# Suffix sums of the prompt stick-breaking attention moved from fp32 matmuls to pairs of float32r matmuls on a high and a low part

A Trainium2 kernel in raw Bass, reviewed for correctness before it was run.

## The reference

~~~python
import math
import jax
import jax.numpy as jnp
from jax import lax
import numpy as np
D_MODEL = 1024
BATCH = 1
SEQ = 512
DEPTH = 1
DEC_BATCH = 8
DEC_SEQ = 4
PAST_LEN = 2048
PAGE_SIZE = 128
HEAD_DIM = 64
H_SB = 8
H_DIL = 8
D_SB = H_SB * HEAD_DIM
D_DIL = H_DIL * HEAD_DIM
DIL_CONFIGS = ((128, 1), (512, 4), (2048, 16))
DIL_SPAN = 128
WIN_MAX = 2048
Q_BLOCK = 128
ROPE_THETA = 10000.0
SB_BIAS_INIT = -6.0
PEER_HEADS = 8
PEER_NKEYS = 128
PEER_N = PEER_NKEYS * PEER_NKEYS
PEER_DKEY = 256
PEER_TOPK = 16
PEER_TOKEN_BLOCK = 256
DN_ALPHA = (2.0 * DEPTH) ** 0.25
DN_BETA = (8.0 * DEPTH) ** -0.25
LN_EPS = 1e-5
kernel_name = 'hybrid_stickbreak_dilated_peer_step'
def layer_norm(x, g, b):
    xf = x.astype(jnp.float32)
    mu = jnp.mean(xf, axis=-1, keepdims=True)
    var = jnp.mean(jnp.square(xf - mu), axis=-1, keepdims=True)
    y = (xf - mu) * lax.rsqrt(var + LN_EPS)
    return (y * g.astype(jnp.float32) + b.astype(jnp.float32)).astype(x.dtype)
def rope(x, pos):
    half = HEAD_DIM // 2
    inv = ROPE_THETA ** (-jnp.arange(half, dtype=jnp.float32) / half)
    ang = pos.astype(jnp.float32)[:, None] * inv[None, :]
    cos = jnp.cos(ang)[:, None, :]
    sin = jnp.sin(ang)[:, None, :]
    xf = x.astype(jnp.float32)
    x1, x2 = xf[..., :half], xf[..., half:]
    return jnp.concatenate([x1 * cos - x2 * sin, x2 * cos + x1 * sin], axis=-1).astype(x.dtype)
def split_projections(h, w_in):
    p = h @ w_in
    cuts = [D_SB, 2 * D_SB, 3 * D_SB, 3 * D_SB + D_DIL, 3 * D_SB + 2 * D_DIL]
    parts = jnp.split(p, cuts, axis=-1)
    lead = h.shape[:-1]
    heads = (H_SB, H_SB, H_SB, H_DIL, H_DIL, H_DIL)
    return [pp.reshape(lead + (nh, HEAD_DIM)) for pp, nh in zip(parts, heads)]
def stick_breaking_weights(z, mask):
    log_keep = jnp.where(mask, jax.nn.log_sigmoid(-z), 0.0)
    later = lax.cumsum(log_keep, axis=z.ndim - 1, reverse=True) - log_keep
    return jnp.where(mask, jnp.exp(jax.nn.log_sigmoid(z) + later), 0.0)
def sb_prompt(q, k, v, bias):
    B, S, H, Dh = q.shape
    nb = S // Q_BLOCK
    qb = q.reshape(B, nb, Q_BLOCK, H, Dh).transpose(1, 0, 2, 3, 4)
    kpos = jnp.arange(S)
    scale = HEAD_DIM ** -0.5
    b = bias.astype(jnp.float32)[:, None, None]
    def block(args):
        qi, bi = args
        z = jnp.einsum('bqhd,bkhd->bhqk', qi, k, preferred_element_type=jnp.float32) * scale + b
        qpos = bi * Q_BLOCK + jnp.arange(Q_BLOCK)
        mask = kpos[None, :] < qpos[:, None]
        w = stick_breaking_weights(z, mask)
        return jnp.einsum('bhqk,bkhd->bqhd', w.astype(v.dtype), v)
    o = lax.map(block, (qb, jnp.arange(nb)))
    return o.transpose(1, 0, 2, 3, 4).reshape(B, S, H, Dh)
def sb_sample(q, k_new, v_new, k_past, v_past, bias):
    P = k_past.shape[1]
    T = q.shape[1]
    scale = HEAD_DIM ** -0.5
    z_past = jnp.einsum('bthd,bkhd->bhtk', q, k_past, preferred_element_type=jnp.float32)
    z_new = jnp.einsum('bthd,bkhd->bhtk', q, k_new, preferred_element_type=jnp.float32)
    z = jnp.concatenate([z_past, z_new], axis=-1) * scale + bias.astype(jnp.float32)[:, None, None]
    mask = jnp.concatenate([jnp.ones((T, P), bool),
                            jnp.arange(T)[None, :] < jnp.arange(T)[:, None]], axis=-1)
    w = stick_breaking_weights(z, mask).astype(v_new.dtype)
    return (jnp.einsum('bhtk,bkhd->bthd', w[..., :P], v_past)
            + jnp.einsum('bhtk,bkhd->bthd', w[..., P:], v_new))
def dilated_band(q, k, v, dil):
    B, S, H, Dh = q.shape
    L = S // dil
    N = B * dil
    def to_sub(x):
        return x.reshape(B, L, dil, H, Dh).transpose(0, 2, 1, 3, 4).reshape(N, L, H, Dh)
    qs, ks, vs = to_sub(q), to_sub(k), to_sub(v)
    nb = -(-L // Q_BLOCK)
    Lp = nb * Q_BLOCK
    pad_tail = Lp - L
    qs = jnp.pad(qs, ((0, 0), (0, pad_tail), (0, 0), (0, 0)))
    ks = jnp.pad(ks, ((0, 0), (Q_BLOCK, pad_tail), (0, 0), (0, 0)))
    vs = jnp.pad(vs, ((0, 0), (Q_BLOCK, pad_tail), (0, 0), (0, 0)))
    qb = qs.reshape(N, nb, Q_BLOCK, H, Dh)
    kb = ks.reshape(N, nb + 1, Q_BLOCK, H, Dh)
    vb = vs.reshape(N, nb + 1, Q_BLOCK, H, Dh)
    kband = jnp.concatenate([kb[:, :-1], kb[:, 1:]], axis=2)
    vband = jnp.concatenate([vb[:, :-1], vb[:, 1:]], axis=2)
    z = jnp.einsum('nbqhd,nbkhd->nbhqk', qb, kband,
                   preferred_element_type=jnp.float32) * (HEAD_DIM ** -0.5)
    qi = jnp.arange(Q_BLOCK)[:, None]
    kj = jnp.arange(2 * Q_BLOCK)[None, :]
    dist = Q_BLOCK + qi - kj
    blk = jnp.arange(nb)[:, None, None]
    valid = (dist >= 0) & (dist <= DIL_SPAN) & ((blk > 0) | (kj >= Q_BLOCK))
    z = jnp.where(valid[None, :, None], z, -jnp.inf)
    lse = jax.nn.logsumexp(z, axis=-1)
    p = jnp.exp(z - lse[..., None]).astype(v.dtype)
    o = jnp.einsum('nbhqk,nbkhd->nbqhd', p, vband).reshape(N, Lp, H, Dh)[:, :L]
    lse = lse.transpose(0, 1, 3, 2).reshape(N, Lp, H)[:, :L]
    o = o.reshape(B, dil, L, H, Dh).transpose(0, 2, 1, 3, 4).reshape(B, S, H, Dh)
    lse = lse.reshape(B, dil, L, H).transpose(0, 2, 1, 3).reshape(B, S, H)
    return o, lse
def dilated_sample(q, kc, vc, n_buf):
    DB, T, H, Dh = q.shape
    steps = jnp.arange(DIL_SPAN + 1)
    outs, lses = [], []
    for _, dil in DIL_CONFIGS:
        idx = n_buf + jnp.arange(T)[:, None] - dil * steps[None, :]
        valid = idx >= 0
        flat = jnp.clip(idx, 0).reshape(-1)
        kg = jnp.take(kc, flat, axis=1).reshape(DB, T, DIL_SPAN + 1, H, Dh)
        vg = jnp.take(vc, flat, axis=1).reshape(DB, T, DIL_SPAN + 1, H, Dh)
        z = jnp.einsum('bthd,btjhd->bhtj', q, kg,
                       preferred_element_type=jnp.float32) * (HEAD_DIM ** -0.5)
        z = jnp.where(valid[None, None], z, -jnp.inf)
        lse = jax.nn.logsumexp(z, axis=-1)
        p = jnp.exp(z - lse[..., None]).astype(vc.dtype)
        outs.append(jnp.einsum('bhtj,btjhd->bthd', p, vg))
        lses.append(lse.transpose(0, 2, 1))
    return outs, lses
def merge_by_denominator(outs, lses):
    w = jax.nn.softmax(jnp.stack(lses, axis=0), axis=0)
    o = jnp.einsum('cbsh,cbshd->bshd', w, jnp.stack(outs, axis=0).astype(jnp.float32))
    return o.astype(outs[0].dtype)
def peer_ffn(x, wq, subkeys, u_tab, v_tab):
    n = x.shape[0]
    nb = -(-n // PEER_TOKEN_BLOCK)
    xb = jnp.pad(x, ((0, nb * PEER_TOKEN_BLOCK - n), (0, 0))).reshape(nb, PEER_TOKEN_BLOCK, D_MODEL)
    K = PEER_TOPK
    def block(xi):
        q = (xi @ wq).reshape(PEER_TOKEN_BLOCK, PEER_HEADS, 2, PEER_DKEY // 2)
        s = jnp.einsum('nhcd,ckd->nhck', q, subkeys, preferred_element_type=jnp.float32)
        sv, si = lax.top_k(s, K)
        cand = (sv[:, :, 0, :, None] + sv[:, :, 1, None, :]).reshape(PEER_TOKEN_BLOCK, PEER_HEADS, K * K)
        cid = (si[:, :, 0, :, None] * PEER_NKEYS + si[:, :, 1, None, :]).reshape(PEER_TOKEN_BLOCK, PEER_HEADS, K * K)
        top_s, pos = lax.top_k(cand, K)
        eid = jnp.take_along_axis(cid, pos, axis=-1)
        g = jax.nn.softmax(top_s, axis=-1)
        hpre = jnp.einsum('nd,nhkd->nhk', xi, u_tab[eid], preferred_element_type=jnp.float32)
        a = (jax.nn.gelu(hpre, approximate=False) * g).astype(xi.dtype)
        return jnp.einsum('nhk,nhkd->nd', a, v_tab[eid])
    return lax.map(block, xb).reshape(nb * PEER_TOKEN_BLOCK, D_MODEL)[:n]
def finish_layer(x, o_sb, o_dil, w_out, ln1_g, ln1_b, peer_wq, peer_subkeys, peer_u, peer_v, ln2_g, ln2_b):
    lead = x.shape[:-1]
    mixed = jnp.concatenate([o_sb.reshape(lead + (D_SB,)), o_dil.reshape(lead + (D_DIL,))], axis=-1) @ w_out
    h1 = layer_norm(DN_ALPHA * x + mixed, ln1_g, ln1_b)
    f = peer_ffn(h1.reshape(-1, D_MODEL), peer_wq, peer_subkeys, peer_u, peer_v).reshape(h1.shape)
    return layer_norm(DN_ALPHA * h1 + f, ln2_g, ln2_b)
def setup_inputs(seed: int = 0) -> dict:
    key = jax.random.key(seed)
    ks = jax.random.split(key, 20)
    n_pages = PAST_LEN // PAGE_SIZE
    n_used = DEC_BATCH * n_pages
    n_pool = n_used + n_used // 4
    page_table = jax.random.permutation(ks[0], n_pool)[:n_used].reshape(DEC_BATCH, n_pages).astype(jnp.int32)
    n_buf = min(WIN_MAX, PAST_LEN)
    d_in = 3 * D_SB + 3 * D_DIL
    col_scale = jnp.concatenate([jnp.ones((2 * D_SB,)), jnp.full((D_SB,), DN_BETA),
                                 jnp.ones((2 * D_DIL,)), jnp.full((D_DIL,), DN_BETA)])
    w_in = jax.random.normal(ks[1], (D_MODEL, d_in), jnp.float32) * (D_MODEL ** -0.5) * col_scale[None, :]
    w_out = jax.random.normal(ks[2], (D_SB + D_DIL, D_MODEL), jnp.float32) * ((D_SB + D_DIL) ** -0.5) * DN_BETA
    return {
        'x_prompt': jax.random.normal(ks[3], (BATCH, SEQ, D_MODEL), jnp.float32),
        'x_sample': jax.random.normal(ks[4], (DEC_BATCH, DEC_SEQ, D_MODEL), jnp.float32),
        'cache_k_sb': jax.random.normal(ks[5], (n_pool, PAGE_SIZE, H_SB, HEAD_DIM), jnp.float32),
        'cache_v_sb': jax.random.normal(ks[6], (n_pool, PAGE_SIZE, H_SB, HEAD_DIM), jnp.float32) * DN_BETA,
        'page_table': page_table,
        'state_k_win': jax.random.normal(ks[7], (DEC_BATCH, n_buf, H_DIL, HEAD_DIM), jnp.float32),
        'state_v_win': jax.random.normal(ks[8], (DEC_BATCH, n_buf, H_DIL, HEAD_DIM), jnp.float32) * DN_BETA,
        'w_in': w_in,
        'w_out': w_out,
        'sb_logit_bias': SB_BIAS_INIT + 0.1 * jax.random.normal(ks[17], (H_SB,), jnp.float32),
        'ln1_g': 1.0 + 0.02 * jax.random.normal(ks[9], (D_MODEL,), jnp.float32),
        'ln1_b': 0.02 * jax.random.normal(ks[10], (D_MODEL,), jnp.float32),
        'peer_wq': jax.random.normal(ks[11], (D_MODEL, PEER_HEADS * PEER_DKEY), jnp.float32) * (D_MODEL ** -0.5),
        'peer_subkeys': jax.random.normal(ks[12], (2, PEER_NKEYS, PEER_DKEY // 2), jnp.float32) * ((PEER_DKEY // 2) ** -0.5),
        'peer_u': jax.random.normal(ks[13], (PEER_N, D_MODEL), jnp.float32) * (D_MODEL ** -0.5),
        'peer_v': jax.random.normal(ks[14], (PEER_N, D_MODEL), jnp.float32) * DN_BETA,
        'ln2_g': 1.0 + 0.02 * jax.random.normal(ks[15], (D_MODEL,), jnp.float32),
        'ln2_b': 0.02 * jax.random.normal(ks[16], (D_MODEL,), jnp.float32),
    }
def reference(x_prompt, x_sample, cache_k_sb, cache_v_sb, page_table, state_k_win, state_v_win,
              w_in, w_out, sb_logit_bias, ln1_g, ln1_b, peer_wq, peer_subkeys, peer_u, peer_v, ln2_g, ln2_b):
    B, S, _ = x_prompt.shape
    DB, T, _ = x_sample.shape
    n_pages = page_table.shape[1]
    past_len = n_pages * PAGE_SIZE
    n_buf = state_k_win.shape[1]
    qa, ka, va, qd, kd, vd = split_projections(x_prompt, w_in)
    pos_p = jnp.arange(S)
    qd = rope(qd, pos_p)
    kd = rope(kd, pos_p)
    o_sb_p = sb_prompt(qa, ka, va, sb_logit_bias)
    outs_p, lses_p = [], []
    for _, dil in DIL_CONFIGS:
        o, l = dilated_band(qd, kd, vd, dil)
        outs_p.append(o)
        lses_p.append(l)
    o_dil_p = merge_by_denominator(outs_p, lses_p)
    y_prompt = finish_layer(x_prompt, o_sb_p, o_dil_p, w_out, ln1_g, ln1_b,
                            peer_wq, peer_subkeys, peer_u, peer_v, ln2_g, ln2_b)
    keep_p = min(WIN_MAX, S)
    qa_s, ka_s, va_s, qd_s, kd_s, vd_s = split_projections(x_sample, w_in)
    pos_s = past_len + jnp.arange(T)
    qd_s = rope(qd_s, pos_s)
    kd_s = rope(kd_s, pos_s)
    k_past = jnp.take(cache_k_sb, page_table, axis=0).reshape(DB, past_len, H_SB, HEAD_DIM)
    v_past = jnp.take(cache_v_sb, page_table, axis=0).reshape(DB, past_len, H_SB, HEAD_DIM)
    o_sb_s = sb_sample(qa_s, ka_s, va_s, k_past, v_past, sb_logit_bias)
    kc = jnp.concatenate([state_k_win, kd_s], axis=1)
    vc = jnp.concatenate([state_v_win, vd_s], axis=1)
    outs_s, lses_s = dilated_sample(qd_s, kc, vc, n_buf)
    o_dil_s = merge_by_denominator(outs_s, lses_s)
    y_sample = finish_layer(x_sample, o_sb_s, o_dil_s, w_out, ln1_g, ln1_b,
                            peer_wq, peer_subkeys, peer_u, peer_v, ln2_g, ln2_b)
    keep_s = min(WIN_MAX, n_buf + T)
    return (y_prompt, y_sample,
            ka.reshape(B, S // PAGE_SIZE, PAGE_SIZE, H_SB, HEAD_DIM),
            va.reshape(B, S // PAGE_SIZE, PAGE_SIZE, H_SB, HEAD_DIM),
            ka_s, va_s,
            kd[:, S - keep_p:], vd[:, S - keep_p:],
            kc[:, n_buf + T - keep_s:], vc[:, n_buf + T - keep_s:])
_drawn_inputs = setup_inputs
def setup_inputs(seed=0):
    import zlib
    import numpy as np
    out = dict(_drawn_inputs(seed))
    spreads = {}
    factors = {'sb_logit_bias': 8.0, 'ln2_g': 2.86, 'ln2_b': 2.857}
    for name, (base, spread) in spreads.items():
        noise = np.random.default_rng([zlib.crc32(name.encode()), seed]).standard_normal(out[name].shape)
        drawn = base * np.exp(spread * noise) if base else spread * noise
        out[name] = jnp.asarray(drawn.astype(out[name].dtype))
    for name, factor in factors.items():
        out[name] = (out[name] * factor).astype(out[name].dtype)
    return out
~~~

## The kernel before

This version passed the check below.

Parts that the change does not touch are left out, as marked.

~~~python
from contextlib import ExitStack
import numpy as np
import concourse.bass as bass
from concourse import mybir
F32 = mybir.dt.float32
F32R = mybir.dt.float32r
BF16 = mybir.dt.bfloat16
I32 = mybir.dt.int32
U32 = mybir.dt.uint32
ALU = mybir.AluOpType
ACT = mybir.ActivationFunctionType
AX_X = mybir.AxisListType.X
P = 128
D = 1024
KD = D // P
SEQ = 512
DB, DT = 8, 4
NS = DB * DT
N = SEQ + NS
NT = 5
NP = NT * P
H, HD = 8, 64
DH = H * HD
NPAIR = H // 2
PAGES = 16
N_POOL = 160
PAST = PAGES * P
WIN = 2048
SPAN = 128
DILS = (1, 4, 16)
TK = 16
NK = 128
PH = 8
HALF = N // 2
ND = 3 * P
NTD = ND // P
GROUP = P // NS
KK = TK * 8 // GROUP
SCALE = HD ** -0.5
ALPHA = 2.0 ** 0.25
EPS = 1e-5
NEG = -1e30
LOWEST = -3.0e38
BANK = 512
CHUNK = 32
NCHUNK = ND // CHUNK
SET = 4
SETS = NK // SET
PLACES = SET + 1
SAMPLE_PLACE = 3
NEAR = 4
FAR = 3
NW = NEAR + FAR
K_SLOTS = 8
ALL_COLUMNS = 52992
KEPT = 2 * NT * D + 5 * P + 384
PROJ_R = 2 * KD * (N + DH)
ATTENTION = 2 * NT * DH + 2 * (H + NPAIR) * NS + NPAIR * DB * NS
SAMPLE_R = 5 * 2 * DH + 2 * (PAGES + 1) * H * DT
H1_R = 2 * KD * ND
H1_REST = NP - ND
PARTS = ((0, 0), (0, 1), (1, 0))
PEER = 3 * PH * TK * TK + 3 * NT * NK + 3 * NT * 2 * PH * TK
EXPERT_R = 2 * (2 * D + 2 * D + 2 * ND)
WQ_R = 2 * 2 * KD * 2 * P
def constants():
    r = np.arange(P)
    ident = np.eye(P, dtype=np.float32)
    tri = (r[:, None] >= r[None, :]).astype(np.float32)
    ones = np.ones((P, P), np.float32)
    diag = np.where(r[None, :] > r[:, None], 0.0, NEG)
    iota = np.broadcast_to(r, (P, P))
    square = np.concatenate([ident, tri, ones, diag, iota], axis=1).astype(np.float32)
    def log_count(dist):
        count = ((dist >= 0) & (dist <= SPAN)).astype(np.int64)
# ... lines 76 to 84 left out
    rows = WIN + np.tile(t, H)
# ... lines 86 to 90 left out
    new = np.where((s[:, None] // DT == np.arange(DB)[None, :])[:, :, None]
                   & ((s % DT)[:, None, None] < np.tile(t, H)[None, None, :]), 0.0, NEG)
# ... lines 93 to 107 left out
class Steps:
    def __init__(self, eng, sem):
        self.eng, self.sem, self.base, self.n = eng, sem, 0, 0
    def do(self, ins):
        ins.then_inc(self.sem, 1)
        self.n += 1
    def wait(self, back=0):
        self.eng.wait_ge(self.sem, self.base + (self.n - back))
    def link(self, ins):
        self.do(ins)
        self.wait()
    def enter(self, i, per_turn):
# ... lines 120 to 124 left out
def build(nc, x_prompt, x_sample, cache_k_sb, cache_v_sb, page_table, state_k_win, state_v_win,
# ... lines 126 to 129 left out
    with ExitStack() as ctx:
        kept = ctx.enter_context(nc.sbuf_tensor("kept", [P, KEPT], F32))
        pages_sb = ctx.enter_context(nc.sbuf_tensor("pages_sb", [1, DB * PAGES], I32))
        psum = ctx.enter_context(nc.psum_tensor("psum", [P, 8 * BANK], F32))
        gates_dram = nc.dram_tensor("gates_dram", [NCHUNK, P, NK * CHUNK], F32).ap()
        gelu_dram = nc.dram_tensor("gelu_dram", [SETS, P, ND], F32).ap()
        made = {}
        AGAIN = {"early_in_0": "dl_out_scaled", "early_in_1": "dl_scores", "early_turned": "dl_turn",
# ... lines 138 to 148 left out
        def sem(name):
            name = AGAIN.get(name, name)
            if name not in made:
                made[name] = ctx.enter_context(nc.semaphore(name))
            return made[name]
        place, era, era_tensor = [0], ExitStack(), [None]
        def take_in(stack, name, cols):
            era_tensor[0] = stack.enter_context(nc.sbuf_tensor(name, [P, cols], F32)), cols, place[0]
# ... lines 157 to 173 left out
        sq = take(5 * P)
        ident, tri, ones, diag, iota = (sq[:, i * P:(i + 1) * P] for i in range(5))
        small = take(384)
        o_t = take(KD * NP).rearrange("p (c n) -> p c n", c=KD)
        ERA = place[0]
# ... lines 179 to 185 left out
        SAMPLE = place[0]
# ... lines 187 to 191 left out
        WORK = place[0]
        over = sem("stage_over")
        WITHOUT_POOL = (1,)
# ... lines 195 to 211 left out
        steps = {}
        def own_steps(eng, name):
            if name not in steps:
                steps[name] = Steps(eng, sem(f"{name}_step"))
            return steps[name]
        WC = DH // 2
        w_sb = [take(KD // 2 * WC, WORK + e * KD // 2 * WC).rearrange("p (k c) -> p k c", c=WC) for e in range(2)]
        proj_tensor = work_era.enter_context(nc.sbuf_tensor("projection_parts", [P, PROJ_R], F32R))
        x_r = proj_tensor[:, 0:2 * KD * N].rearrange("p (s k n) -> p s k n", s=2, k=KD)
        w_in_r = [proj_tensor[:, 2 * KD * (N + e * WC):2 * KD * (N + (e + 1) * WC)].rearrange("p (s k c) -> p s k c", s=2, k=KD)
               for e in range(2)]
        rope_a = attention_tensor[:, 2 * NT * DH:2 * NT * DH + NT * H * 32]
# ... lines 224 to 227 left out
        GROUPS = ("q_sb", "k_sb", "q_dil", "k_dil", "v_sb", "v_dil")
        COLUMN = {"q_sb": 0, "k_sb": 1, "v_sb": 2, "q_dil": 3, "k_dil": 4, "v_dil": 5}
# ... lines 230 to 232 left out
        NG_IN = 2 * len(GROUPS)
        X_IN = ("x_prompt_in", "x_in_1", "x_in_2", "x_in_3", "small_in")
# ... lines 235 to 376 left out
        def _(dve):
# ... lines 378 to 385 left out
            def qk_copy(c):
                kind = GROUPS[c].split("_")[1]
                for t in range(NT):
# ... lines 389 to 394 left out
                    else:
                        to = q_z[kind].rearrange("p (c e) n -> p c e n", e=2)
                        dve.tensor_copy(to[64:128, :, 1, t * P:t * P + r], src[64:128]).then_inc(sem("qk_copied_dve"), 1)
            st = own_steps(dve, "dve")
            def rope(c):
                dve.wait_ge(sem("proj_copied"), 10 * c + 10)
# ... lines 401 to 403 left out
                cos, sin = (a.rearrange("p (t o d) -> p t o d", t=NT, o=1).to_broadcast([P, NT, H, 32])
                            for a in (cos_sb, sin_sb))
                st.do(dve.tensor_tensor(ta, x1, cos, ALU.mult))
                st.link(dve.tensor_tensor(tb, x2, sin, ALU.mult))
                st.do(dve.tensor_tensor(rope_a, rope_a, rope_b, ALU.subtract))
                st.link(dve.tensor_tensor(x1, x1, sin, ALU.mult))
                st.link(dve.tensor_tensor(tb, x2, cos, ALU.mult))
                st.link(dve.tensor_tensor(x2, x1, tb, ALU.add))
                dve.tensor_copy(x1, ta).then_inc(sem("roped"), 1)
            def w_low(g):
                if g < NG_IN:
                    for e in range(2):
                        dve.wait_ge(sem("w_high"), 2 * g + e + 1)
                        ks = slice(4 * e, 4 * e + 4)
                        dve.tensor_tensor(w_in_r[g % 2][:, 1, ks, :], w_sb[e], w_in_r[g % 2][:, 0, ks, :], ALU.subtract)\
                            .then_inc(sem("w_low"), 1)
            for u in range(2 * NT):
                dve.wait_ge(sem("x_high"), u + 1)
                ks, cols = slice(4 * (u % 2), 4 * (u % 2) + 4), slice(u // 2 * P, u // 2 * P + rows_of(u // 2))
                dve.tensor_tensor(x_r[:, 1, ks, cols], bank(u % 4).rearrange("p (k n) -> p k n", k=4)[:, :, 0:rows_of(u // 2)],
                                  x_r[:, 0, ks, cols], ALU.subtract).then_inc(sem("x_low"), 1)
            w_low(0)
            w_low(1)
            dve.wait_ge(sem("angles_in"), 2 * 16)
            for c in range(5):
                w_low(2 * c + 2)
                w_low(2 * c + 3)
                if c >= 1:
                    qk_copy(c - 1)
                if c in (2, 3):
                    rope(c)
            dve.wait_ge(sem("q_copied_act"), 10)
            dve.wait_ge(sem("qk_copied_dve"), 20)
            dve.wait_ge(sem("roped"), 2)
            for kind in ("sb", "dil"):
                dve.tensor_copy(q_s[kind], q_z[kind][:, :, SEQ:N]).then_inc(sem("sample_apart"), 1)
                dve.tensor_copy(k_s[kind], k_t[kind][:, :, SEQ:N]).then_inc(sem("sample_apart"), 1)
            st.link(dve.memset(q_wide, 0.0))
            dve.wait_ge(sem("sample_apart"), 4)
            for pair in range(NPAIR):
                for e in range(2):
                    h = 2 * pair + e
                    dve.tensor_copy(q_wide[:, pair, :, h * DT:(h + 1) * DT],
                                    q_s["dil"][:, h, :].rearrange("p (b t) -> p b t", t=DT))
        for engine in programs:
            programs[engine].append(end_stage)
        KB = SEQ // P
        AT = (0, 512, 1024, 896)
        WIDE = 1280
        work_era.close()
        place[0] = SAMPLE
        take_in(work_era, "prompt_attention", ALL_COLUMNS - SAMPLE)
        place[0] = WORK
        sb_z = [take(WIDE) for _ in range(3)]
        sb_e = [take(WIDE) for _ in range(2)]
        sb_p = [take(WIDE) for _ in range(2)]
        o_nat = take(4 * D).rearrange("p (t d) -> p t d", t=4)
        counts = take(4 * SEQ).rearrange("p (t k) -> p t k", t=4)
        bias = small[:, 0:8]
        bias_ht = small[:, 8:40].rearrange("p (h t) -> p h t", h=H)
        MOVES = (11, 0, 0, 0, 1, 1, 1, 1, 1)
        def move_state(pool, turn):
            for n in range(sum(MOVES[:turn]), sum(MOVES[:turn + 1])):
                b = n // 2
                to, frm = ((k_win_sample, state_k_win), (v_win_sample, state_v_win))[n % 2]
                pool.dma_start(to[b].rearrange("w h d -> (w h d)")[0:(WIN - DT) * DH],
                               frm[b].rearrange("w h d -> (w h d)")[DT * DH:WIN * DH]).then_inc(sem("window_moved"), 16)
        def region(kb):
            return slice(AT[kb], AT[kb] + SEQ - kb * P)
        @part("sp")
        def _(sp):
            sp.dma_start(bias, sb_logit_bias.rearrange("(o h) -> o h", o=1).to_broadcast([P, H]))\
              .then_inc(sem("counts_in"), 16)
            sp.dma_start(counts, count_prompt.rearrange("p (t k) -> p t k", t=4)).then_inc(sem("counts_in"), 16)
        @part("pool")
        def _(pool):
            pool.wait_ge(sem("counts_in"), 2 * 16)
            move_state(pool, 0)
            pool.wait_ge(sem("v_sb_out"), 2 * 16)
            pool.wait_ge(sem("v_dil_out"), (1 + DB) * 16)
        @part("pe")
        def _(pe):
            def scores(h):
                if h >= 1:
                    pe.wait_ge(sem("sb_logits"), h)
                for kb in range(KB):
                    r = region(kb)
                    pe.matmul(psum[:, r], lhsT=k_t["sb"][:, h // 2, kb * P:(kb + 1) * P],
                              rhs=q_z["sb"][:, h, kb * P:SEQ], start=True, stop=False)
                    last = pe.matmul(psum[:, r.start:r.start + P], lhsT=ident, rhs=diag, start=False, stop=True)
                last.then_inc(sem("sb_scores"), 1)
            def weigh(h):
                pe.wait_ge(sem("sb_weights"), h + 1)
                if h >= 2:
                    pe.wait_ge(sem("sb_out_copied"), h - 1)
                out = bank(6 + h % 2)
                for qb in range(KB):
                    for kb in range(qb + 1):
                        a = AT[kb] + (qb - kb) * P
                        last = pe.matmul(out[:, qb * HD:(qb + 1) * HD], lhsT=sb_z[h % 3][:, a:a + P],
                                         rhs=v_n["sb"][:, kb, h * HD:(h + 1) * HD], start=(kb == 0), stop=(kb == qb))
                last.then_inc(sem("sb_out"), 1)
            scores(0)
            for h in range(H):
                if h + 1 < H:
                    scores(h + 1)
                pe.wait_ge(sem("sb_softplus"), h + 1)
                if h >= 1:
                    pe.wait_ge(sem("sb_exponents"), h)
                sp_h = sb_p[h % 2]
                for kb in range(KB):
                    r = region(kb)
                    last = pe.matmul(bank(3, 3)[:, r], lhsT=tri, rhs=sp_h[:, r], start=True, stop=(kb == KB - 1))
                    for later in range(kb + 1, KB):
                        a = r.start + (later - kb) * P
                        last = pe.matmul(bank(3, 3)[:, a:r.stop], lhsT=ones, rhs=sp_h[:, region(later)],
                                         start=False, stop=(later == KB - 1))
                last.then_inc(sem("sb_sums"), 1)
                if h >= 1:
                    weigh(h - 1)
            weigh(H - 1)
        @part("act")
        def _(act):
            st = own_steps(act, "act")
            def log_part(h):
                e = sb_e[h % 2]
                act.wait_ge(sem("sb_logits"), h + 1)
                if h >= 2:
                    act.wait_ge(sem("sb_softplus"), h - 1)
                st.link(act.activation(e, sb_z[h % 3], ACT.Abs))
                st.link(act.activation(e, e, ACT.Exp, scale=-1.0))
                act.activation(e, e, ACT.Ln, bias=1.0).then_inc(sem("sb_log"), 1)
            def out(h):
                act.wait_ge(sem("sb_out"), h + 1)
                act.activation(o_nat[:, :, h * HD:(h + 1) * HD],
                               bank(6 + h % 2)[:, 0:KB * HD].rearrange("p (t d) -> p t d", t=KB), ACT.Copy)\
                    .then_inc(sem("sb_out_copied"), 1)
            log_part(0)
            for h in range(H):
                if h + 1 < H:
                    log_part(h + 1)
                act.wait_ge(sem("sb_exponents"), h + 1)
                act.activation(sb_z[h % 3], sb_z[h % 3], ACT.Exp).then_inc(sem("sb_weights"), 1)
                if h >= 1:
                    out(h - 1)
            out(H - 1)
        @part("dve")
        def _(dve):
            dve.wait_ge(sem("counts_in"), 2 * 16)
            def logits(h):
                dve.wait_ge(sem("sb_scores"), h + 1)
                if h >= 3:
                    dve.wait_ge(sem("sb_out"), h - 2)
                dve.tensor_scalar(sb_z[h % 3], psum[:, 0:WIDE], SCALE, bias[:, h:h + 1], ALU.mult, ALU.add)\
                    .then_inc(sem("sb_logits"), 1)
            def softplus(h):
                dve.wait_ge(sem("sb_log"), h + 1)
                dve.wait_ge(sem("sb_logits"), h + 1)
                if h >= 2:
                    dve.wait_ge(sem("sb_sums"), h - 1)
                dve.scalar_tensor_tensor(sb_p[h % 2], sb_z[h % 3], 0.0, sb_e[h % 2], ALU.max, ALU.add)\
                    .then_inc(sem("sb_softplus"), 1)
            logits(0)
            softplus(0)
            for h in range(H):
                if h + 1 < H:
                    logits(h + 1)
                dve.wait_ge(sem("sb_sums"), h + 1)
                dve.tensor_tensor(sb_z[h % 3], sb_z[h % 3], bank(3, 3)[:, 0:WIDE], ALU.subtract)\
                    .then_inc(sem("sb_exponents"), 1)
                if h + 1 < H:
                    softplus(h + 1)
        PT_AT = (0, 1, 3, 6)
        dl_p = [take(WIDE, WORK)] + [take(WIDE)]
        dl_t = [take(WIDE) for _ in range(2)]
        dl_max, dl_neg, dl_sum, dl_inv = ([small[:, 64 + 16 * i + 4 * e:68 + 16 * i + 4 * e] for e in range(2)]
                                          for i in range(4))
        assert place[0] <= WORK + 6 * WIDE
        @part("pe")
        def _(pe):
            def scores(h):
                if h >= 1:
                    pe.wait_ge(sem("dl_logits"), 4 * h)
                else:
                    pe.wait_ge(sem("sb_logits"), H)
                    pe.wait_ge(sem("sb_exponents"), H)
                for qb in range(KB):
                    last = pe.matmul(bank(qb)[:, 0:(qb + 1) * P], lhsT=q_z["dil"][:, h, qb * P:(qb + 1) * P],
                                     rhs=k_t["dil"][:, h // 2, 0:(qb + 1) * P], start=True, stop=True)
                last.then_inc(sem("dl_scores"), 1)
            def weigh(h):
                pe.wait_ge(sem("dl_turned"), h + 1)
                if h >= 1:
                    pe.wait_ge(sem("dl_out_scaled"), h)
                for qb in range(KB):
                    for kb in range(qb + 1):
                        a = (PT_AT[qb] + kb) * P
                        c = qb * HD
                        last = pe.matmul(bank(7)[:, c:c + HD], lhsT=dl_t[h % 2][:, a:a + P],
                                         rhs=v_n["dil"][:, kb, h * HD:(h + 1) * HD], start=(kb == 0), stop=(kb == qb))
                last.then_inc(sem("dl_out"), 1)
            scores(0)
            for h in range(H):
                if h + 1 < H:
                    scores(h + 1)
                pe.wait_ge(sem("dl_exp"), 4 * h + 4)
                if h >= 1:
                    pe.wait_ge(sem("dl_turned"), h)
# ... lines 612 to 620 left out
        def _(act):
            def exps(h):
                act.wait_ge(sem("dl_neg"), h + 1)
                for qb in range(KB):
                    a = PT_AT[qb] * P
                    x = dl_p[h % 2][:, a:a + (qb + 1) * P]
# ... lines 627 to 629 left out
            for h in range(H):
# ... lines 631 to 633 left out
                if h >= 2:
                    act.wait_ge(sem("dl_out"), h - 1)
                act.activation(dl_t[h % 2], bank(4, 3)[:, 0:WIDE], ACT.Copy).then_inc(sem("dl_turned"), 1)
        @part("dve")
        def _(dve):
            dve.wait_ge(sem("counts_in"), 2 * 16)
            def logits(h):
# ... lines 641 to 643 left out
                else:
                    dve.wait_ge(sem("sb_out"), H - 1 + h)
                for qb in range(KB):
                    a, w = PT_AT[qb] * P, (qb + 1) * P
                    dve.tensor_tensor_reduce(out=dl_p[h % 2][:, a:a + w], in0=bank(qb)[:, 0:w], in1=counts[:, qb, 0:w],
                                             scale=SCALE, scalar=LOWEST, op0=ALU.add, op1=ALU.max,
                                             accum_out=dl_max[h % 2][:, qb:qb + 1]).then_inc(sem("dl_logits"), 1)
                dve.wait_ge(sem("dl_logits"), 4 * h + 4)
                dve.tensor_scalar(dl_neg[h % 2], dl_max[h % 2], -1.0, None, ALU.mult).then_inc(sem("dl_neg"), 1)
            def scale(h):
                dve.wait_ge(sem("dl_inverse"), h + 1)
                dve.wait_ge(sem("dl_out"), h + 1)
                dve.tensor_tensor(o_nat[:, :, DH + h * HD:DH + (h + 1) * HD],
                                  bank(7)[:, 0:KB * HD].rearrange("p (t d) -> p t d", t=KB),
                                  dl_inv[h % 2].rearrange("p (t o) -> p t o", o=1).to_broadcast([P, KB, HD]), ALU.mult)\
                    .then_inc(sem("dl_out_scaled"), 1)
            logits(0)
# ... lines 661 to 693 left out
        HT = H * DT
        SW = PAGES * HT
        SUMS_AT, EXP_AT, PV_AT = 3, 4, 8
        TOP_AT, EXP_W_AT, NORM_AT, TURN_W_AT, OUT_W_AT = 2, 3, 4, 5, 6
        KEYS_AT, ROWS_AT, STORE_AT = 9, 10, 11
        WK = NW * P
        V_SLOTS, V_PARTS = 4, 4
        work_era.close()
        take_in(work_era, "sample", ALL_COLUMNS - SAMPLE - SAMPLE_R - KD * D)
        parts_tensor = work_era.enter_context(nc.sbuf_tensor("sample_parts", [P, SAMPLE_R], F32R))
# ... lines 704 to 716 left out
        PV_N = 2 * HT + 8
# ... lines 718 to 729 left out
        wo_tensor = work_era.enter_context(nc.sbuf_tensor("w_out_sb", [P, KD * D], F32))
# ... lines 731 to 741 left out
        def over_sequences(eng, turn, st=None, per_turn=0):
            turn(0, True, False)
            with eng.Fori(0, DB - 2) as i:
                if st:
                    st.enter(i, per_turn)
                turn(i + 1, True, True)
                if st:
                    st.leave(DB - 2)
            turn(DB - 1, True, True)
            turn(DB, False, True)
        def more(b):
            return not (isinstance(b, int) and b >= DB - 1)
# ... lines 754 to 756 left out
        def _(sp):
# ... lines 758 to 805 left out
            window_values(0)
            turn(0, True, False)
            with sp.Fori(0, DB - 2) as i:
                turn(i + 1, True, True)
            turn(DB - 1, True, True)
            turn(DB, False, True)
        @part("pe")
        def _(pe):
# ... lines 814 to 821 left out
            for pair in range(NPAIR):
                last = pe.matmul(out[:, :, pair * 8:(pair + 1) * 8].rearrange("p b (e t) -> p b e t", e=2),
                                 lhsT=k_s["sb"][:, pair, :],
                                 rhs=q_s["sb"][:, 2 * pair:2 * pair + 2, :].rearrange("p e (b t) -> p b e t", t=DT),
                                 start=True, stop=True)
            last.then_inc(sem("new_scores"), 1)
            pe.wait_ge(sem("new_softplus"), 1)
            pe.matmul(bank(7)[:, 0:DB * HT], lhsT=tri, rhs=new_p, start=True, stop=True).then_inc(sem("new_sums"), 1)
            def turn_page(b, j):
                pe.wait_ge(sem(f"k_page_{j % K_SLOTS}"), 32 * b + 16 * (j // K_SLOTS) + 16)
# ... lines 832 to 836 left out
            def score(b, j):
# ... lines 838 to 840 left out
                for pair in range(NPAIR):
                    c = j * HT + pair * 8
                    last = pe.matmul(bank(2)[:, c:c + 8].rearrange("p (e t) -> p e t", e=2), lhsT=k_turned[j % 2][:, pair, :],
                                     rhs=q_s["sb"][:, 2 * pair:2 * pair + 2, bass.ds(b * DT, DT)], start=True, stop=True)
                last.then_inc(sem("page_scored"), 1)
            def sums(b):
                pe.wait_ge(sem("seq_stored"), 2 * b + 1)
                pe.wait_ge(sem("seq_suffix"), b + 1)
                pe.matmul(bank(4), lhsT=tri, rhs=ss_p[:, 0:SW], start=True, stop=False)
                pe.matmul(bank(4), lhsT=ones, rhs=ss_c[:, HT:SW + HT], start=False, stop=True).then_inc(sem("seq_sums"), 1)
            def weigh(b, j):
                if j == 0:
# ... lines 853 to 955 left out
        def _(act):
            st = own_steps(act, "act")
            act.drain().then_inc(sem("page_copied"), 2)
            act.activation(v_new_r[:, 0, :], v_n["sb"][:, 4, :], ACT.Copy).then_inc(sem("new_v_high"), 1)
            act.wait_ge(sem("new_logits"), 1)
            st.link(act.activation(new_e[0:NS], new_z[0:NS], ACT.Abs))
            st.link(act.activation(new_e[0:NS], new_e[0:NS], ACT.Exp, scale=-1.0))
            act.activation(new_e[0:NS], new_e[0:NS], ACT.Ln, bias=1.0).then_inc(sem("new_log"), 1)
            act.wait_ge(sem("new_exponents"), 1)
# ... lines 965 to 976 left out
            def turn(b, pages, before):
                for s in range(PAGES):
# ... lines 979 to 990 left out
                    if s == 0:
                        act.wait_ge(sem("seq_logits"), 2 * b + 1)
                        st.link(act.activation(ss_e, ss_z[:, 0:SW], ACT.Abs))
                        st.link(act.activation(ss_e, ss_e, ACT.Exp, scale=-1.0))
                        act.activation(ss_e, ss_e, ACT.Ln, bias=1.0).then_inc(sem("seq_log"), 1)
                    if s == EXP_AT:
                        act.wait_ge(sem("seq_exponents"), b)
                        st.do(act.activation(ss_z[:, 0:SW], ss_z[:, 0:SW], ACT.Exp))
                        act.wait_ge(sem("seq_out"), b)
                        st.wait()
# ... lines 1001 to 1008 left out
        def _(dve):
            st = own_steps(dve, "dve")
            st.link(dve.tensor_copy(bias_ht, bias.rearrange("p (h o) -> p h o", o=1).to_broadcast([P, H, DT])))
            st.do(dve.memset(new_z, 0.0))
            st.do(dve.memset(new_p, 0.0))
            flat_bias = small[:, 8:40]
            st.do(dve.memset(dw_p, 0.0))
            st.do(dve.memset(dw_rows, 0.0))
            st.do(dve.memset(dw_t, 0.0))
            turned = bank(6, 2).rearrange("p (m n) -> p m n", m=NW + 1)
            dve.wait_ge(sem("masks_in"), 3 * 16)
            st.wait()
            st.link(dve.tensor_tensor(by_b(mask_sb)[0:NS], by_b(mask_sb)[0:NS],
                                      flat_bias[0:NS].rearrange("p (o n) -> p o n", o=1).to_broadcast([NS, DB, HT]), ALU.add))
            st.do(dve.memset(pv_rows, 0.0))
            dve.wait_ge(sem("new_v_high"), 1)
            dve.tensor_tensor(v_new_r[:, 1, :], v_n["sb"][:, 4, :], v_new_r[:, 0, :], ALU.subtract).then_inc(sem("new_v_low"), 1)
            dve.wait_ge(sem("new_scores"), 1)
            dve.scalar_tensor_tensor(new_z[0:NS], bank(6)[0:NS, 0:DB * HT], SCALE, mask_sb[0:NS], ALU.mult, ALU.add)\
                .then_inc(sem("new_logits"), 1)
            dve.wait_ge(sem("new_log"), 1)
            dve.scalar_tensor_tensor(new_p[0:NS], new_z[0:NS], 0.0, new_e[0:NS], ALU.max, ALU.add)\
                .then_inc(sem("new_softplus"), 1)
            dve.wait_ge(sem("new_sums"), 1)
            dve.tensor_tensor(new_z[0:NS], new_z[0:NS], bank(7)[0:NS, 0:DB * HT], ALU.subtract)\
                .then_inc(sem("new_exponents"), 1)
            dve.wait_ge(sem("new_weights"), 1)
# ... lines 1036 to 1042 left out
            def window_logits(b):
                dve.wait_ge(sem("dw_scores"), b + 2)
                st.do(dve.tensor_tensor(dw_p[0:HT, WK:WK + NS], bank(6, 2)[0:HT, WK:WK + NS],
                                        fresh_sb[0:HT, bass.ds(b * NS, NS)], ALU.add))
                dve.tensor_tensor_reduce(out=dw_p[0:HT, 0:WK], in0=bank(6, 2)[0:HT, 0:WK], in1=window_sb[0:HT],
                                         scale=SCALE, scalar=LOWEST, op0=ALU.add, op1=ALU.max, accum_out=dw_max)\
                    .then_inc(sem("dw_logits"), 1)
                st.wait()
                dve.tensor_scalar(dw_p[0:HT, WK:WK + NS], dw_p[0:HT, WK:WK + NS], SCALE, None, ALU.mult)\
                    .then_inc(sem("dw_logits"), 1)
                dve.wait_ge(sem("dw_logits"), 2 * b + 2)
                st.link(dve.tensor_reduce(dw_max2, dw_p[0:HT, WK:WK + NS], AX_X, ALU.max))
                st.link(dve.tensor_tensor(dw_top, dw_max, dw_max2, ALU.max))
                dve.tensor_scalar(dw_top, dw_top, -1.0, None, ALU.mult).then_inc(sem("dw_top"), 1)
            def normalise(b):
# ... lines 1058 to 1111 left out
            def page_step(b, s):
                if True:
                    if s == 0:
                        dve.wait_ge(sem("seq_log"), b)
                        dve.wait_ge(sem("seq_logits"), 2 * b + 1)
                        st.do(dve.scalar_tensor_tensor(ss_p[:, 0:SW], ss_z[:, 0:SW], 0.0, ss_e, ALU.max, ALU.add))
                        st.link(dve.tensor_scalar(ss_p[:, SW:SW + HT], by_b(new_p)[:, bass.ds(b - 1, 1), :]
                                                  .rearrange("p o n -> p (o n)"), 1.0, None, ALU.mult))
                        st.do(dve.tensor_copy(ss_c[:, SW:SW + HT], ss_p[:, SW:SW + HT]))
                        st.link(dve.tensor_tensor(ss_c[:, 0:SW], ss_p[:, 0:SW], ss_p[:, HT:SW + HT], ALU.add))
                        for step in (2, 4, 8, 16):
                            w = SW + HT - step * HT
                            ins = dve.tensor_tensor(ss_c[:, 0:w], ss_c[:, 0:w], ss_c[:, step * HT:SW + HT], ALU.add)
                            if step < 16:
                                st.link(ins)
                            else:
                                ins.then_inc(sem("seq_suffix"), 1)
                    if s == SUMS_AT:
                        dve.wait_ge(sem("seq_sums"), b)
                        dve.tensor_tensor(ss_z[:, 0:SW], ss_z[:, 0:SW], bank(4), ALU.subtract).then_inc(sem("seq_exponents"), 1)
                    if s == EXP_AT:
                        dve.wait_ge(sem("weights_high"), b)
                        dve.tensor_tensor(w_r[:, :, 1, :], z_pages, w_r[:, :, 0, :], ALU.subtract)\
                            .then_inc(sem("weights_low"), 1)
                    for j in values_at(s + 1):
                        dve.wait_ge(sem("page_v_high"), PAGES * (b - 1) + j + 1)
                        dve.tensor_tensor(v_parts[j % V_PARTS][:, 1], v_page[j % V_SLOTS], v_parts[j % V_PARTS][:, 0], ALU.subtract)\
                            .then_inc(sem("page_v_low"), 1)
            def close(b, pages, before):
# ... lines 1141 to 1145 left out
                if before:
                    dve.wait_ge(sem("seq_turned"), b)
                    cols = pv_cols.rearrange("p (c n) -> p c n", c=NPAIR)
                    st.link(dve.tensor_copy(pv_cols[:, 0:NPAIR * 2 * HT].rearrange("p (c n) -> p c n", c=NPAIR),
                                            bank(4).rearrange("p (c n) -> p c n", c=NPAIR)[:, :, 0:2 * HT]))
                    for e in range(2):
# ... lines 1152 to 1160 left out
        h1_r = ctx.enter_context(nc.sbuf_tensor("h1_parts", [P, H1_R], F32R))[:, :]\
            .rearrange("p (s k n) -> p s k n", s=2, k=KD)
        open_era("peer", PEER)
        h1_f = era.enter_context(nc.sbuf_tensor("h1_whole", [P, KD * ND], F32))[:, :].rearrange("p (k n) -> p k n", k=KD)
        wq_era = ExitStack()
        h1_rest = wq_era.enter_context(nc.sbuf_tensor("h1_rest", [P, 2 * KD * H1_REST], F32R))[:, :]\
# ... lines 1167 to 1169 left out
        S_COPY = KEPT + 3 * PH * TK * TK
# ... lines 1171 to 1176 left out
        def layer_norm(dve, st, x, g, b, count, r=P):
            for half in range(2):
                st.do(dve.bn_stats(stats[0:r, half, :], x[:, half * 512:(half + 1) * 512]))
            st.wait()
            dve.bn_aggr(mean_var[0:r], stats[0:r]).then_inc(sem("variance"), 1)
# ... lines 1182 to 1232 left out
        def _(dve):
# ... lines 1234 to 1236 left out
            def low(t):
                for half in range(2):
# ... lines 1239 to 1241 left out
                    dve.tensor_tensor(h1_tile(1, ks, t), bank(4 + u % 4).rearrange("p (k n) -> p k n", k=4),
                                      h1_tile(0, ks, t), ALU.subtract).then_inc(sem("h1_low"), 1)
            for t in range(NT):
                dve.wait_ge(sem("mixed"), t + 1)
# ... lines 1246 to 1254 left out
        COLS = (ND, H1_REST)
        NC = 2 * PH
        NWQ = NC // 2
# ... lines 1258 to 1261 left out
        NTP = NT - 1
        NCG = NC // GROUP
# ... lines 1264 to 1273 left out
        wq_tensor = wq_era.enter_context(nc.sbuf_tensor("wq_parts", [P, WQ_R], F32R))
# ... lines 1275 to 1373 left out
        def _(dve):
            dve.wait_ge(sem("subkeys_turn"), 1)
            dve.tensor_copy(keys_t, bank(7)[:, 0:2 * P].rearrange("p (c n) -> p c n", c=2)).then_inc(sem("subkeys_turned"), 1)
            def low(g):
                dve.wait_ge(sem("w_high"), 2 * NG_IN + g + 1)
                dve.tensor_tensor(wq_r[g % 2][:, 1], wq_sb[g % 2], wq_r[g % 2][:, 0], ALU.subtract).then_inc(sem("w_low"), 1)
            st = own_steps(dve, "dve")
            low(0)
# ... lines 1382 to 1415 left out
        def top_k(dve, st, found, found_f, heads, turn):
# ... lines 1417 to 1426 left out
            dve.tensor_tensor(by_head(gate_e), best[:, 0:heads, :], best[:, 0:heads, 0:1].to_broadcast([P, heads, TK]),
                              ALU.subtract).then_inc(sem("best_less"), 1)
            flat_i = best_i[:, 0:heads, :].rearrange("p h k -> p (h k)")
            st.do(dve.tensor_scalar(digit_u[0][:, 0:n], flat_i, 4, None, ALU.logical_shift_right))
# ... lines 1431 to 1454 left out
        HALF_C = CHUNK // 2
        TILE_CHUNKS = P // CHUNK
        QUARTER = CHUNK // 4
        early_u = [y.rearrange("p (k d) -> p k d", k=KD) for y in (y_t, y_s)]
        EXP_AFTER = {1: 0, 5: 1, 10: 2, 15: 3, 22: 4}
        BLOCK_OF = {1: 17, 2: 18, 3: 19, 4: 25, 5: 26, 6: 27, 7: 28, 8: 29, 9: 30, 10: 31}
        FIRST_OF = ((0, 12), (12, 17), (20, 25))
# ... lines 1462 to 1661 left out
        expert_r = era.enter_context(nc.sbuf_tensor("expert_parts", [P, EXPERT_R], F32R))
# ... lines 1663 to 1677 left out
        FULL = 2 * (SET - 1)
# ... lines 1679 to 1743 left out
        def _(pe):
# ... lines 1745 to 1754 left out
            def hidden(x, s, half):
# ... lines 1756 to 1762 left out
                if half == 1:
                    last.then_inc(sem("h_ready"), 1)
            def add_up(x, s, first=False, final=False):
                pe.wait_ge(sem("v_low"), x + 3)
                pe.wait_ge(sem("weight_low"), x + 3)
# ... lines 1768 to 1850 left out
        def _(dve):
# ... lines 1852 to 1857 left out
            def u_low(x, s, half):
                dve.wait_ge(sem("u_high"), 2 * x + half + 1)
                ks = slice(4 * half, 4 * half + 4)
                dve.tensor_tensor(u_t[s][:, 1, ks, :], bank(7).rearrange("p (k j) -> p k j", k=4),
                                  u_t[s][:, 0, ks, :], ALU.subtract).then_inc(sem("u_low"), 1)
            def v_low(x, s):
                dve.wait_ge(sem("v_high"), x + 1)
                dve.tensor_tensor(v_r[s][:, 1, :], v_sb[s], v_r[s][:, 0, :], ALU.subtract).then_inc(sem("v_low"), 1)
            def gate(x, turn, k):
                if k % SET == 0:
# ... lines 1868 to 1874 left out
            def weight_low(x, s, k):
                dve.wait_ge(sem("weight_high"), x + 1)
                dve.tensor_tensor(weight[s][:, 1, :], weight_of(k), weight[s][:, 0, :], ALU.subtract).then_inc(sem("weight_low"), 1)
            def dot(q, p):
                dve.wait_ge(sem(f"u_rows_in_{p}"), 16 * q + 16)
# ... lines 1880 to 1939 left out
        LAST_ORDER = (NTD, NT - 1) + tuple(range(NTD))
# ... lines 1941 to 1991 left out
_INS = ["x_prompt", "x_sample", "cache_k_sb", "cache_v_sb", "page_table", "state_k_win", "state_v_win",
        "w_in", "w_out", "sb_logit_bias", "ln1_g", "ln1_b", "peer_wq", "peer_subkeys", "peer_u", "peer_v",
        "ln2_g", "ln2_b"]
_OUTS = [(1, SEQ, D), (DB, DT, D), (1, SEQ // P, P, H, HD), (1, SEQ // P, P, H, HD), (DB, DT, H, HD),
         (DB, DT, H, HD), (1, SEQ, H, HD), (1, SEQ, H, HD), (DB, WIN, H, HD), (DB, WIN, H, HD)]
def kernel(**inputs):
# ... lines 1998 to 2004 left out
    for name, a in given.items():
        arrays[f"in_{name}_dram"] = a
        args.append(nc.dram_tensor(f"in_{name}_dram", a.shape, mybir.dt.from_np(a.dtype), kind="ExternalInput").ap())
    for i, shape in enumerate(_OUTS):
        args.append(nc.dram_tensor(f"out_{i}_dram", shape, F32, kind="ExternalOutput").ap())
# ... lines 2010 to 2013 left out
~~~

## The change

The suffix sums of the softplus terms are computed by multiplying with a triangular and an all-ones matrix. This version does those products in float32r. DVE rounds each head's softplus row to a high part, subtracts it to get a low part, and PE accumulates both parts into the same PSUM region, so precision stays near fp32 with faster matmuls. The float32r copies of the parts and of `tri` and `ones` are placed in the projection stage's float32r tensor, which that stage no longer needs.

~~~diff
--- before.py
+++ after.py
@@ -457,8 +457,10 @@
         sb_z = [take(WIDE) for _ in range(3)]
         sb_e = [take(WIDE) for _ in range(2)]
         sb_p = [take(WIDE) for _ in range(2)]
         o_nat = take(4 * D).rearrange("p (t d) -> p t d", t=4)
+        sp_r = [proj_tensor[:, 2 * e * WIDE:2 * (e + 1) * WIDE].rearrange("p (x n) -> p x n", x=2) for e in range(2)]
+        tri_r, ones_r = (proj_tensor[:, 4 * WIDE + e * P:4 * WIDE + (e + 1) * P] for e in range(2))
         counts = take(4 * SEQ).rearrange("p (t k) -> p t k", t=4)
         bias = small[:, 0:8]
         bias_ht = small[:, 8:40].rearrange("p (h t) -> p h t", h=H)
         MOVES = (11, 0, 0, 0, 1, 1, 1, 1, 1)
@@ -509,16 +511,18 @@
                     scores(h + 1)
                 pe.wait_ge(sem("sb_softplus"), h + 1)
                 if h >= 1:
                     pe.wait_ge(sem("sb_exponents"), h)
-                sp_h = sb_p[h % 2]
                 for kb in range(KB):
                     r = region(kb)
-                    last = pe.matmul(bank(3, 3)[:, r], lhsT=tri, rhs=sp_h[:, r], start=True, stop=(kb == KB - 1))
+                    for x in range(2):
+                        last = pe.matmul(bank(3, 3)[:, r], lhsT=tri_r, rhs=sp_r[h % 2][:, x, r], start=(x == 0),
+                                         stop=(kb == KB - 1 and x == 1))
                     for later in range(kb + 1, KB):
                         a = r.start + (later - kb) * P
-                        last = pe.matmul(bank(3, 3)[:, a:r.stop], lhsT=ones, rhs=sp_h[:, region(later)],
-                                         start=False, stop=(later == KB - 1))
+                        for x in range(2):
+                            last = pe.matmul(bank(3, 3)[:, a:r.stop], lhsT=ones_r, rhs=sp_r[h % 2][:, x, region(later)],
+                                             start=False, stop=(later == KB - 1 and x == 1))
                 last.then_inc(sem("sb_sums"), 1)
                 if h >= 1:
                     weigh(h - 1)
             weigh(H - 1)
@@ -548,8 +552,9 @@
                     out(h - 1)
             out(H - 1)
         @part("dve")
         def _(dve):
+            st = own_steps(dve, "dve")
             dve.wait_ge(sem("counts_in"), 2 * 16)
             def logits(h):
                 dve.wait_ge(sem("sb_scores"), h + 1)
                 if h >= 3:
@@ -560,10 +565,14 @@
                 dve.wait_ge(sem("sb_log"), h + 1)
                 dve.wait_ge(sem("sb_logits"), h + 1)
                 if h >= 2:
                     dve.wait_ge(sem("sb_sums"), h - 1)
-                dve.scalar_tensor_tensor(sb_p[h % 2], sb_z[h % 3], 0.0, sb_e[h % 2], ALU.max, ALU.add)\
+                st.link(dve.scalar_tensor_tensor(sb_p[h % 2], sb_z[h % 3], 0.0, sb_e[h % 2], ALU.max, ALU.add))
+                st.link(dve.tensor_copy(sp_r[h % 2][:, 0, :], sb_p[h % 2]))
+                dve.tensor_tensor(sp_r[h % 2][:, 1, :], sb_p[h % 2], sp_r[h % 2][:, 0, :], ALU.subtract)\
                     .then_inc(sem("sb_softplus"), 1)
+            st.do(dve.tensor_copy(tri_r, tri))
+            st.do(dve.tensor_copy(ones_r, ones))
             logits(0)
             softplus(0)
             for h in range(H):
                 if h + 1 < H:
~~~

## The check

The check is the build for the chip, then a run in the instruction-level simulator with its race detector on. The run must end, and the outputs must be finite and agree with the reference within bounds. The ways it can end:

A. it passes
B. a data race: two accesses to the same memory (SBUF, PSUM or DRAM) that nothing orders, a PSUM bank conflict among them
C. a semaphore race: a wait that different increments can meet, or an increment or clear that is not ordered with a wait and can change what the wait sees
D. deadlock or hang: instructions wait on each other for ever, whether the build finds the cycle, the simulator stops, or the run times out
E. NaN or inf turns up in an output or on the way
F. wrong values: finite, but they differ from the reference by more than the check allows
G. a read of memory that was never written or still holds another tile's data, or an access out of bounds
H. the build refuses the kernel: no space, an operand or instruction that the hardware rules do not allow, or a check of the builder such as low-precision accumulation
I. the chip stops the program with an error

## The review, before the run

**Where the new buffers lie (least trust).** `sp_r`, `tri_r` and `ones_r` are views of `proj_tensor`, columns 0 to 4·1280 + 256 = 5376. That tensor was entered in `work_era`. The attention stage runs `work_era.close()` and then `take_in(work_era, "prompt_attention", ALL_COLUMNS - SAMPLE)`, so its bytes now belong to `prompt_attention`. No `take` reserves them, and `sb_z`, `sb_e`, `sb_p`, `o_nat` and `counts` are still taken contiguously from `WORK`.

Some layout lines are left out, but the sizes bound the answer.
- KEPT is 11264 and ATTENTION is 6912, so SAMPLE is about 18176.
- `q_z` (2·8·544) and `k_t` (2·4·544) take 13056, so WORK is about 31232.
- PROJ_R is 16896 and everything must end by 52992. `proj_tensor` therefore starts no later than 36096, which is WORK+4864.
- It starts no earlier than WORK+2048, because `w_sb` sits below it.

Offsets from WORK:
- `sb_z` 0–3840
- `sb_e` 3840–6400
- `sb_p` 6400–8960
- `o_nat` 8960–13056
- `counts` 13056–15104

With the latest start:
- `sp_r[0]` is 4864–7424
- `sp_r[1]` is 7424–9984
- `tri_r` and `ones_r` are 9984–10240, inside `o_nat[:, 1, 0:256]`

Every start in the bound overlaps live buffers.

**Ordering of the overlap, first trip.**
- PE's sums for head 0 wait for `sb_softplus` 1 and read `sp_r[0]` at 4864–7424.
- ACT's `log_part(1)` writes `sb_e[1]` at 5120–6400 after waiting only for `sb_logits` 2.
- `logits(1)` needs `sb_scores` 2. PE signals that from `scores(1)`, which it issues before the sums of head 0.
- Nothing makes ACT wait for `sb_sums`, so the read and the write are unordered.
- With the earliest start (WORK+2048), `sp_r[0]` covers part of `sb_z[1]`. DVE's `logits(1)` then writes that without waiting for `sb_sums` 1, which is again unordered.

**`tri_r` and `ones_r`.** With the latest start, ACT's `out(0)` and `out(1)` write `o_nat[:, 1, 0:128]`, exactly `tri_r`. `out(2)` and `out(3)` overwrite `ones_r`. The sums of head 2 wait for `sb_softplus` 3 and `sb_exponents` 2, and neither implies `sb_out_copied`. This is another unordered pair, and it ruins the matrix for the later heads.

**Closed tensor used after its era.** `k_t` and `q_z` appear to be used the same way in the passing version, at SAMPLE to WORK, which the new era deliberately skips. Building from a closed handle therefore probably works. The skipped range does not cover `proj_tensor`.

**Intended synchronisation, overlap aside.** `softplus` links the fp32 result, links the rounded copy, then increments `sb_softplus` once on the low part. PE's wait of `h + 1` still matches. Reuse of `sp_r[h % 2]` is covered by `sb_sums` h−1. The two matrix copies use `st.do`, and the first `st.link` waits for the whole step count, so they finish before `sb_softplus` 1. `own_steps` carries its count on to the sample stage. These are safe.

**PSUM.** Each region starts with x=0 and accumulates x=1 and the later blocks before the next region opens. Regions 1 (512–896) and 3 (896–1024) share a bank, but region 1 is complete before region 3's start matmul. The Trainium skill's PSUM page says such a start clears only written-bits, so the finished sums stay. `stop` falls on the last matmul of each group.

**Shapes and dtypes.** Both matmul operands are float32r, widths are 128 to 512, and no output crosses a bank. Zeros and ones are exact in float32r. A high and a low part should keep the numerics within bounds.

**Uninitialised reads and deadlock.** All parts are written before PE reads them, and no new wait cycle appears.

Every start the bound allows gives an unordered pair in the first head, so the race detector should report before any comparison of values.

A 3%, B 86%, C 1%, D 1%, E 1%, F 4%, G 1%, H 3%, I 0%

Forecast: B

## The result

The version read memory that it had not written, or went out of bounds.

~~~text
RuntimeError: Attempt to read data for sbuf tensor projection_parts (id: 10) accessed memory that's potentially conflicting with
  - prompt_attention (line 156, 
~~~

## The repair

A later version passed the same check. Against the failing version:

~~~diff
--- before.py
+++ after.py
@@ -446,26 +446,28 @@
                     dve.tensor_copy(q_wide[:, pair, :, h * DT:(h + 1) * DT],
                                     q_s["dil"][:, h, :].rearrange("p (b t) -> p b t", t=DT))
         for engine in programs:
             programs[engine].append(end_stage)
         KB = SEQ // P
         AT = (0, 512, 1024, 896)
         WIDE = 1280
         work_era.close()
         place[0] = SAMPLE
-        take_in(work_era, "prompt_attention", ALL_COLUMNS - SAMPLE)
+        SUMS_R = 4 * WIDE + 2 * P
+        take_in(work_era, "prompt_attention", ALL_COLUMNS - SAMPLE - SUMS_R)
+        sums_tensor = work_era.enter_context(nc.sbuf_tensor("sums_parts", [P, SUMS_R], F32R))
         place[0] = WORK
         sb_z = [take(WIDE) for _ in range(3)]
         sb_e = [take(WIDE) for _ in range(2)]
         sb_p = [take(WIDE) for _ in range(2)]
         o_nat = take(4 * D).rearrange("p (t d) -> p t d", t=4)
-        sp_r = [proj_tensor[:, 2 * e * WIDE:2 * (e + 1) * WIDE].rearrange("p (x n) -> p x n", x=2) for e in range(2)]
-        tri_r, ones_r = (proj_tensor[:, 4 * WIDE + e * P:4 * WIDE + (e + 1) * P] for e in range(2))
+        sp_r = [sums_tensor[:, 2 * e * WIDE:2 * (e + 1) * WIDE].rearrange("p (x n) -> p x n", x=2) for e in range(2)]
+        tri_r, ones_r = (sums_tensor[:, 4 * WIDE + e * P:4 * WIDE + (e + 1) * P] for e in range(2))
         counts = take(4 * SEQ).rearrange("p (t k) -> p t k", t=4)
         bias = small[:, 0:8]
         bias_ht = small[:, 8:40].rearrange("p (h t) -> p h t", h=H)
         MOVES = (11, 0, 0, 0, 1, 1, 1, 1, 1)
         def move_state(pool, turn):
             for n in range(sum(MOVES[:turn]), sum(MOVES[:turn + 1])):
                 b = n // 2
                 to, frm = ((k_win_sample, state_k_win), (v_win_sample, state_v_win))[n % 2]
                 pool.dma_start(to[b].rearrange("w h d -> (w h d)")[0:(WIN - DT) * DH],
~~~

## Which parts matter

Each of these was run through the same check:

- only the part of the repair at lines 455 to 455 (from `take_in(work_era, "prompt_attention", ALL_COLUMNS - SAMPLE)`) of the failing version: read memory that it had not written, or went out of bounds, as before

## Why

The fault is in the two added lines that build the new buffers as views of `proj_tensor`: `sp_r = [proj_tensor[:, 2 * e * WIDE:2 * (e + 1) * WIDE]...` and `tri_r, ones_r = (proj_tensor[:, 4 * WIDE + e * P:...`. `proj_tensor` is `projection_parts`, entered with `work_era.enter_context(nc.sbuf_tensor("projection_parts", [P, PROJ_R], F32R))`.

Just before these lines the code runs `work_era.close()`, which ends that allocation. It then runs `take_in(work_era, "prompt_attention", ALL_COLUMNS - SAMPLE)`, which gives everything from `SAMPLE` to column 52992 to `prompt_attention`. The Python handle still works, but its bytes have a new owner.

The overlap is with buffers in use, not only with spare columns of the new tensor.
- PROJ_R is 2·8·(544 + 512) = 16896, so `proj_tensor` starts at column 36096 at the latest.
- The new views are 4·1280 + 2·128 = 5376 columns, so they end at 41472 at the latest.
- The stage takes 15104 columns from `WORK`. With `WORK` near 31232, an estimate because its lines are left out, that is up to about 46336.

With the latest start the views therefore lie among `sb_e`, `sb_p` and `o_nat`.

The message names both tensors: a read of `projection_parts` touched memory potentially conflicting with `prompt_attention`. It speaks of a read. The copies into `tri_r` and `ones_r` are writes that DVE issues earlier.

The first read through the new views that the program can reach is in `softplus(0)`: the subtract that takes `sp_r[h % 2][:, 0, :]` as its second input. PE's reads come later, behind `pe.wait_ge(sem("sb_softplus"), h + 1)`. The printed message names no instruction, so it is not settled which read was refused.

The repair has two parts.
- It shrinks `prompt_attention` by `SUMS_R` = 5376 columns and opens `sums_tensor` of that size as an allocation of its own. By the estimate above the stage still fits: 46336 against 52992 − 5376 = 47616.
- It points `sp_r`, `tri_r` and `ones_r` at `sums_tensor`.

The run of the first part alone, with the views still on `proj_tensor`, failed as before. Reserving space is thus not enough; the views must move. Moving them without the reservation was not run, and `sums_tensor` would have no definition.

Together the two parts cure the fault. The sums then own bytes that no `take` of this stage hands out, so neither ACT nor DVE can write over them through `sb_e`, `sb_z` or `o_nat`.

The matmul loops, the `start` and `stop` flags, the `st.link` chain and the semaphore counts are unchanged by the repair and passed with it. They have nothing to do with the failure.

It is not settled whether the simulator refuses by the allocation now open over the bytes or by who last wrote them. The earlier version seems to read `q_z` and `k_t` under `prompt_attention` without complaint, which hints that more than an open allocation is needed. Neither the message nor the printed lines decide it.

## On a chip

It would do harm on a chip, where an address carries no tensor name. With the latest possible start `tri_r` and `ones_r` lie inside `o_nat`, and ACT's `out(h)` overwrites them while later heads still multiply by them, so the sums would be wrong. This rests on the code and its printed sizes, with the exact start on lines left out; no run on a chip is shown.

## The review in hindsight

The review named the cause: its first section says the bytes of `proj_tensor` "now belong to `prompt_attention`" and that no `take` reserves them. It chose B, with G at 1%.

The step that went wrong is the last one: "Every start the bound allows gives an unordered pair in the first head, so the race detector should report before any comparison of values." It weighed the race detector only against the comparison of values. It did not weigh it against the refusal of a read of bytes that another allocation owns.

Two earlier lines closed that path. "Building from a closed handle therefore probably works" treated the closed handle as a question for the build alone. "All parts are written before PE reads them" answered G only for unwritten memory, not for bytes with another owner.

If a read is refused by the allocation now open over its bytes, the order in the code favoured G; if it is refused by who last wrote them, the order alone does not tell, because DVE had just written the columns it reads. In `softplus(0)` DVE reads `sp_r[h % 2][:, 0, :]` before it increments `sb_softplus`. Both first-head pairs that the review works out need PE's sums of head 0, which wait for that increment. The first read through the stale handle therefore comes before either pair.

The sizes and, for the latest start, the overlap with `o_nat` were worked out correctly, and the finding that the semaphores and PSUM groups were safe agrees with the repaired version.

## What to carry to other kernels

When a change reuses a tensor from an earlier stage, find the `close()` of the stack that owned it and the allocation that follows. That a handle still slices does not show that it owns its bytes. Reserve the space in the new stage and move every view to it, or keep the old views' bytes out of every `take` of the new stage, as this kernel seems to do for `q_z` and `k_t`; in the run of one part, reserving space while the views stayed behind failed as before. When such an overlap is found, look at the reads through the stale handle, because a refusal of one of them can come before any race or wrong value.
